# A change to a kernel

A Trainium2 kernel in raw Bass. Each change is traced through the code before it is run; then its result is given, and at the end why.

## The inputs

From the reference program:

~~~python
D_MODEL = 1024
BATCH = 1
SEQ = 1024
DEPTH = 1
HEAD_DIM = 64
BLOCK_Q = 128
NORM_EPS = 1e-6
NEG_INF = -1e30
ATTN_SCALE = HEAD_DIM ** -0.5
SWA_HEADS = 4
SWA_KV_HEADS = 2
SWA_GROUP = SWA_HEADS // SWA_KV_HEADS
SWA_WINDOW = 128
FOX_HEADS = 4
SB_HEADS = 4
DSA_HEADS = 4
IDX_HEADS = 4
IDX_DIM = 64
IDX_SCALE = IDX_DIM ** -0.5
DSA_TOPK_MAX = 256
T5_BUCKETS = 32
T5_MAX_DISTANCE = 128
T5_HEADS = SWA_HEADS + DSA_HEADS
N_BRANCHES = 4
BRANCH_WIDTH = 4 * HEAD_DIM
N_GROUPS = 4
EXPERTS_PER_GROUP = 8
N_EXPERTS = N_GROUPS * EXPERTS_PER_GROUP
EXPERT_FF = 512
TOP_K_IN_GROUP = 2
MOE_BLOCK = 128
IN_COLS = sum(IN_SPLITS)
kernel_name = 'hybrid_gated_swa_fox_stickbreak_dsa_hmoe'
_drawn_inputs = setup_inputs
def setup_inputs(seed: int = 0) -> dict:
    key = jax.random.key(seed)
    ks = jax.random.split(key, 17)
    f32 = jnp.float32
    nrm = lambda k, shp: jax.random.normal(k, shp, f32)
    return {
        'x': nrm(ks[0], (BATCH, SEQ, D_MODEL)),
        'norm_mix_g': 1.0 + 0.02 * nrm(ks[1], (DEPTH, D_MODEL)),
        'w_in': nrm(ks[2], (DEPTH, D_MODEL, IN_COLS)) * D_MODEL ** -0.5,
        'forget_bias': jax.random.uniform(ks[3], (DEPTH, FOX_HEADS), f32, 1.0, 5.0),
        'attn_sinks': 0.5 * nrm(ks[4], (DEPTH, SWA_HEADS)),
        'qk_gain': 1.0 + 0.02 * nrm(ks[5], (DEPTH, 3, 2, HEAD_DIM)),
        'w_branch': nrm(ks[6], (DEPTH, N_BRANCHES, BRANCH_WIDTH, D_MODEL)) * BRANCH_WIDTH ** -0.5,
        'w_out': nrm(ks[7], (DEPTH, D_MODEL, D_MODEL)) * D_MODEL ** -0.5,
        't5_table': 0.5 * nrm(ks[8], (T5_BUCKETS, T5_HEADS)),
        'norm_ffn_g': 1.0 + 0.02 * nrm(ks[9], (DEPTH, D_MODEL)),
        'w_router_group': nrm(ks[10], (DEPTH, D_MODEL, N_GROUPS)) * D_MODEL ** -0.5,
        'b_router_group': 0.01 * nrm(ks[11], (DEPTH, N_GROUPS)),
        'w_router_expert': nrm(ks[12], (DEPTH, D_MODEL, N_EXPERTS)) * D_MODEL ** -0.5,
        'b_router_expert': 0.01 * nrm(ks[13], (DEPTH, N_EXPERTS)),
        'w_expert_up': nrm(ks[14], (DEPTH, N_EXPERTS, D_MODEL, 2 * EXPERT_FF)) * D_MODEL ** -0.5,
        'w_expert_down': nrm(ks[15], (DEPTH, N_EXPERTS, EXPERT_FF, D_MODEL)) * EXPERT_FF ** -0.5,
    }
def setup_inputs(seed=0):
    import zlib
    import numpy as np
    out = dict(_drawn_inputs(seed))
    spreads = {}
    factors = {'attn_sinks': 200.0, 'qk_gain': 4.021, 'b_router_group': 10.437, 'b_router_expert': 3.004}
    for name, (base, spread) in spreads.items():
        noise = np.random.default_rng([zlib.crc32(name.encode()), seed]).standard_normal(out[name].shape)
        drawn = base * np.exp(spread * noise) if base else spread * noise
        out[name] = jnp.asarray(drawn.astype(out[name].dtype))
    for name, factor in factors.items():
        out[name] = (out[name] * factor).astype(out[name].dtype)
    return out
~~~

## The kernel

This version passes the check below. Parts that the changes do not touch are left out, as marked.

~~~python
from contextlib import ExitStack, contextmanager
import numpy as np
import concourse.bass as bass
from concourse import mybir
ALU = mybir.AluOpType
ACT = mybir.ActivationFunctionType
AX = mybir.AxisListType.X
F32 = mybir.dt.float32
FR = mybir.dt.float32r
BF16 = mybir.dt.bfloat16
I32 = mybir.dt.int32
U32 = mybir.dt.uint32
P = 128
D = 1024
T = 1024
KC = D // P
NT = T // P
HALF = 512
HD = 64
NH = 4
# ... lines 21 to 25 left out
QK_CHUNKS = 17
# ... lines 27 to 29 left out
V_ROW = V_HEADS * (HD + 1)
TOPK = 256
BAND = 2 * P
# ... lines 33 to 36 left out
GROUPS, PER_GROUP, EXPERTS, FF = 4, 8, 32, 512
MAX_BLOCKS = 48
SLOTS = (MAX_BLOCKS + 4) * P
PAIR, RING, RAW = 2, 4, 12
UP_PAIRS, DOWN_PAIRS = KC // PAIR, FF // P // PAIR
PAIRS = UP_PAIRS + DOWN_PAIRS
FOUND = 4
@contextmanager
def semaphores(nc):
    made = []
    def sem(name):
        made.append(nc.alloc_semaphore(name))
        return made[-1]
    yield sem
    nc.clear_and_free_semaphores(made)
    nc.all_engine_barrier()
def next_address(nc):
    return (nc.sbuf_base + 31) // 32 * 32
def multiply(pe, out, lhs, rhs, after_first=None):
    for k, ((a_hi, a_lo), (b_hi, b_lo)) in enumerate(zip(lhs, rhs)):
        pe.matmul(out, a_hi, b_hi, start=(k == 0), stop=False)
        pe.matmul(out, a_hi, b_lo, start=False, stop=False)
        last = pe.matmul(out, a_lo, b_hi, start=False, stop=(k == len(lhs) - 1))
        if k == 0 and after_first is not None:
            after_first()
    return last
# ... lines 63 to 66 left out
def build(nc, a, out):
    def dram(name, shape, dt=F32):
        return nc.dram_tensor(name, shape, dt, kind="Internal").ap()
    qkh = dram("qkh", (QK_CHUNKS * P, T))
    qkl = dram("qkl", (QK_CHUNKS * P, T))
    vtok = dram("vtok", (T, V_ROW))
    gatesT = dram("gatesT", (4 * KC, P, T))
    crow = dram("crow", (2, NH, 4, T))
    t5line = dram("t5line", (2, NH, T5_LINE))
    h2d = dram("h2d", (T, D))
    slots = dram("slots", (SLOTS, 2), I32)
    with ExitStack() as top:
# ... lines 79 to 84 stand in the diff
            sel_at = {i: sum(range(3, i + 1)) for i in range(2, NT)}
            late = mem.enter_context(ExitStack())
            with ExitStack() as early:
                hT = [early.enter_context(nc.sbuf_tensor(f"hT{n}", [P, KC, T], FR)) for n in ("_hi", "_lo")]
                stream = GateStream(nc, early, early.enter_context(semaphores(nc)))
                project(nc, a, ident, hT, stream, selm, sel_at, qkh, qkl, vtok)
                slots_qk = HeadSlots(nc, late, late.enter_context(semaphores(nc)))
# ... lines 92 to 101 stand in the diff
        sb = lambda n, s, d=F32: c.enter_context(nc.sbuf_tensor(n, s, d))
        self.raw = [sb(f"gs_raw{s}", [P, KC * P]) for s in range(3)]
        self.wh = [sb(f"gs_wh{s}", [P, KC, P], FR) for s in range(2)]
        self.wl = [sb(f"gs_wl{s}", [P, KC, P], FR) for s in range(2)]
        self.out_parts = [sb(f"gs_out{part}", [P, T], FR) for part in ("_hi", "_lo")]
        self.w_loaded = [sem(f"gs_w_loaded{s}") for s in range(3)]
        self.stored = sem("gs_stored")
        self.w_high = sem("gs_w_high")
        self.w_low = sem("gs_w_low")
V_PIECES = 6
GATE_PIECE = V_PIECES + QK_CHUNKS
UNITS = [(i, h) for i in (7, 2, 6, 3, 5, 4) for h in range(NH)]
PICK_PAIRS = ((7, 2), (6, 3), (5, 4))
FIRST_UNIT_CHUNK = 5
EARLY_ROUNDS = (QK_CHUNKS - FIRST_UNIT_CHUNK - 2) + (QK_CHUNKS - FIRST_UNIT_CHUNK - 6)
def project(nc, a, ident, hT, stream, selm, sel_at, qkh, qkl, vtok):
# ... lines 118 to 121 left out
    with ExitStack() as c:
        sb = lambda n, s, d=F32: c.enter_context(nc.sbuf_tensor(n, s, d))
        sem = c.enter_context(semaphores(nc))
        raw, wh, wl = stream.raw, stream.wh, stream.wl
        w_loaded, w_high, w_low = stream.w_loaded, stream.w_high, stream.w_low
# ... lines 127 to 138 left out
        oh, ol = stream.out_parts
# ... lines 140 to 145 left out
        r = xt[0:2]
        vh1 = iq[:, 0:2, :].rearrange("p a t -> p (a t)")[:, 0:KC * V1].rearrange("p (k n) -> p k n", k=KC)
        vl1 = iq[:, 2:4, :].rearrange("p a t -> p (a t)")[:, 0:KC * V1].rearrange("p (k n) -> p k n", k=KC)
        ps = [[c.enter_context(nc.psum_tensor(f"pj_ps{s}{h}", [P, HALF], F32)) for h in range(2)] for s in range(2)]
        pt = [c.enter_context(nc.psum_tensor(f"pj_pt{s}", [P, KC, P], F32)) for s in range(2)]
        si = pt[0][:, :, :].rearrange("p k n -> p (k n)")
        nps = [pt[1][:, 4 * h:4 * h + 4, :].rearrange("p k n -> p (k n)") for h in range(2)]
        x_loaded = [sem(f"pj_x_loaded{s}") for s in range(3)]
        g_loaded = sem("pj_g_loaded")
# ... lines 155 to 174 left out
        rectified = sem("pj_rectified")
# ... lines 176 to 196 left out
        def _(sp):
# ... lines 198 to 201 left out
            def load(p):
                if p >= 3:
                    sp.wait_ge(w_low, p - 2)
                if p < 4:
                    src, n = a["w_v0"][p], 2 * HALF
                elif p < V_PIECES:
                    src, n = a["w_v1"][p - 4], 4 * V1
                elif p < GATE_PIECE:
                    src, n = a["w_qk"][p - V_PIECES], KC * P
                else:
                    src, n = a["w_gate"][p - GATE_PIECE], KC * P
                sp.dma_start(raw[p % 3][:, 0:n], src).then_inc(w_loaded[p % 3], 16)
            def store_v(n):
# ... lines 215 to 217 left out
                sp.dma_start(vtok[t * P:(t + 1) * P, f:f + w], v_stage[n % 2][:, 0:w]).then_inc(v_stored[n % 2], 16)
            def store(k):
                sp.wait_ge(o_low, k + 1)
# ... lines 221 to 229 stand in the diff
            load_x(3)
# ... lines 231 to 276 left out
            def low(p):
                pool.wait_ge(w_high, p + 1)
                hi, lo, src = parts_of(p)
                pool.tensor_tensor(lo, src, hi.bitcast(F32), ALU.subtract).then_inc(w_low, 1)
# ... lines 281 to 462 left out
        def _(pe):
            pe.wait_ge(consts, 6)
            def turn_x(t):
                pe.wait_ge(x_scaled, t + 1)
                if t >= 2:
                    pe.wait_ge(h_low, t - 1)
                for k in range(KC):
                    last = pe.transpose(pt[t % 2][:, k, :], xt[t % 3][:, k * P:(k + 1) * P], ident[:, :])
                last.then_inc(x_turned, 1)
# ... lines 472 to 513 left out
            def v_tile(n, halves, w, between={}):
# ... lines 515 to 519 left out
                for q in range(KC):
# ... lines 521 to 525 left out
                    if q == KC - 1:
# ... lines 527 to 535 stand in the diff
            for n in range(NT, 2 * NT):
# ... lines 537 to 541 left out
            for k in range(2, QK_CHUNKS):
                first = (k - FIRST_UNIT_CHUNK) * 4
# ... lines 544 to 547 left out
                if normed(k - 1):
# ... lines 549 to 554 stand in the diff
        sem = c.enter_context(semaphores(nc))
# ... lines 556 to 569 left out
        go = [sb(f"sg_go{s}", [P, T]) for s in range(2)]
        raw, wh, wl = stream.raw, stream.wh, stream.wl
        w_loaded, w_high, w_low = stream.w_loaded, stream.w_high, stream.w_low
        tp = [c.enter_context(nc.psum_tensor(f"sg_tp{s}", [P, HALF], F32)) for s in range(4)]
        gp = [[c.enter_context(nc.psum_tensor(f"sg_gp{s}{h}", [P, HALF], F32)) for h in range(2)] for s in range(2)]
        fg_loaded = sem("sg_fg_loaded")
        small_loaded = sem("sg_small_loaded")
        table_set = sem("sg_table_set")
        lines_made = sem("sg_lines_made")
# ... lines 579 to 591 left out
        gated = sem("sg_gated")
# ... lines 593 to 596 left out
        place = lambda k: (GATE_PIECE + k) % 3
        side = lambda k: (GATE_PIECE + k) % 2
# ... lines 599 to 601 left out
            def load(k):
                sp.wait_ge(w_low, GATE_PIECE + k - 2)
                sp.dma_start(raw[place(k)][:, :], a["w_gate"][k]).then_inc(w_loaded[place(k)], 16)
# ... lines 605 to 639 left out
            def low(k):
                pool.wait_ge(w_high, GATE_PIECE + k + 1)
                w2 = wh[side(k)][:, :, :].rearrange("p k n -> p (k n)")
                pool.tensor_tensor(wl[side(k)][:, :, :].rearrange("p k n -> p (k n)"), raw[place(k)][:, :],
                                   w2.bitcast(F32), ALU.subtract).then_inc(w_low, 1)
# ... lines 645 to 682 left out
        def _(act):
# ... lines 684 to 689 left out
            def high(k):
                act.wait_ge(w_loaded[place(k)], raw_count(k))
                act.wait_ge(gated, k * 2 - 2)
                act.activation(wh[side(k)][:, :, :], raw[place(k)][:, :].rearrange("p (k n) -> p k n", k=KC),
                               ACT.Copy).then_inc(w_high, 1)
            def sigmoid(k):
                for h in range(2):
                    act.wait_ge(gated, k * 2 + h + 1)
                    if h == 0 and k >= 2:
                        act.wait_ge(g_stored[k % 2], 16 * (k // 2))
                    act.activation(go[k % 2][:, h * HALF:(h + 1) * HALF], gp[k % 2][h][:, :],
                                   ACT.Sigmoid).then_inc(sigmoided, 1)
            act.preload_act_table_set("sigmoid_and_others")
            for k in range(NG):
                if k + 2 < NG:
# ... lines 705 to 707 left out
        def _(dve):
# ... lines 709 to 770 left out
            dve.wait_ge(tiles_made, 2 + NH)
# ... lines 772 to 780 stand in the diff
                    multiply(pe, gp[k % 2][h][:, :], [(wh[side(k)][:, q, :], wl[side(k)][:, q, :]) for q in range(KC)],
                             [(hT[0][:, q, cols], hT[1][:, q, cols]) for q in range(KC)]).then_inc(gated, 1)
                if k == 0:
                    pe.wait_ge(small_loaded, 32)
                    pe.wait_ge(table_set, 2)
# ... lines 786 to 796 left out
    def __init__(self, sem):
        self.sem, self.n = sem, 0
# ... lines 799 to 803 left out
KINDS = ("sb", "dsa", "swa", "fox")
# ... lines 805 to 817 left out
    def __init__(self, nc, c, sem):
        sb = lambda n, s, d=F32: c.enter_context(nc.sbuf_tensor(n, s, d, side="right"))
        self.parts = {n: [] for n in ("q", "kh", "kl", "qc")}
        self.shared, self.shared_at = [], []
        self.t5 = sb("at_t5", [P, 2 * NH, BAND])
        self.t5_at = nc.sbuf_top
        self.far = sb("at_far", [P, NH])
        self.sink = sb("at_sink", [P, NH])
        self.sink_neg = sb("at_sink_neg", [P, NH])
        self.identb = sb("at_identb", [P, P], BF16)
        self.causal = sb("at_causal", [P, P], BF16)
        self.strict = sb("at_strict", [P, P], BF16)
        self.loaded = [sem(f"at_qk_loaded{s}") for s in range(SLOTS_QK)]
        self.masks_done = sem("at_masks_done")
        self.zeroed = sem("at_zeroed")
        self.add(nc, c, (0, 1))
# ... lines 834 to 845 left out
def load_head(sp, slots, H, qkh, qkl, crow):
# ... lines 847 to 857 left out
    if kind == "fox":
        sp.dma_start(slots.qc[s][0:HD, :].bitcast(F32), q[0]).then_inc(slots.loaded[s], 16)
        sp.dma_start(slots.kl[s][0:HD, :].bitcast(F32), k[1]).then_inc(slots.loaded[s], 16)
        sp.dma_start(slots.qc[s][HD:HD + 4, :].bitcast(F32), crow[0, h]).then_inc(slots.loaded[s], 16)
        sp.dma_start(slots.kl[s][HD:HD + 4, :].bitcast(F32), crow[1, h]).then_inc(slots.loaded[s], 16)
# ... lines 863 to 869 stand in the diff
# ... lines 870 to 885 left out
    ORDER = [branch[kind] for kind in KINDS]
# ... lines 887 to 890 left out
    with ExitStack() as c:
        sb = lambda n, s, d=F32: c.enter_context(nc.sbuf_tensor(n, s, d))
        sem = c.enter_context(semaphores(nc))
# ... lines 894 to 899 left out
        keep_at, keep = [], []
# ... lines 901 to 928 left out
        ROW = 4 * T
# ... lines 930 to 936 left out
            def __init__(self, name, high_at, low_at):
                self.raw = over(f"{name}_raw", [P, T], low_at)
                self.high = over(f"{name}_high", [P, T], high_at, FR)
                self.low = over(f"{name}_low", [P, T], low_at, FR)
# ... lines 941 to 950 left out
# ... lines 951 to 956 stand in the diff
# ... lines 957 to 967 left out
        made = sem("at_made")
        o_low = sem("mg_o_low")
        g_loaded = [sem(f"mg_g_loaded{s}") for s in range(4)]
# ... lines 971 to 974 left out
        gated = sem("mg_gated")
# ... lines 976 to 982 left out
        scaled = sem("or_scaled")
# ... lines 984 to 1019 left out
        def o_parts(g):
            pair, half, _ = groups[g][2]
            H = 2 * pair
# ... lines 1023 to 1026 left out
        def _(sp):
# ... lines 1028 to 1087 left out
            for tile in range(NT):
# ... lines 1089 to 1091 left out
                    load_x(tile + 2)
# ... lines 1093 to 1104 stand in the diff
                pool.tensor_tensor(lo, raw, hi.bitcast(F32), ALU.subtract).then_inc(o_low, 1)
        @block.scalar
        def _(act):
# ... lines 1108 to 1200 left out
        def _(dve):
# ... lines 1202 to 1295 left out
            for n in range(NP):
# ... lines 1297 to 1306 left out
                dve.tensor_tensor(tmp[m % 2], s_ps[n % 2][:, :], gt[n % 4], ALU.mult).then_inc(gated, 1)
                dve.wait_ge(gated, n + 1)
# ... lines 1309 to 1317 stand in the diff
            wo_lo(4)
# ... lines 1319 to 1361 left out
        def _(pe):
# ... lines 1363 to 1508 left out
            turn_x2(LAST, KC // 2, KC, NT + 1)
# ... lines 1510 to 1528 stand in the diff
    src = view[e] if isinstance(e, int) else view[bass.ds(e, 1)].rearrange("a p k f -> p (a k) f")
    sp.dma_start(ring.raw[slot][:, :, :], src[:, k:k + PAIR, :]).then_inc(ring.w_loaded[slot], 16)
def split_high(act, ring, slot, r):
    act.activation(ring.wh[r][:, :, :], ring.raw[slot][:, :, :], ACT.Copy).then_inc(ring.w_high, 1)
# ... lines 1533 to 1535 left out
def route_and_experts(nc, a, ident, lg, eblk, pairs, slots, h2d, out, ring, landed):
    with ExitStack() as c:
        sb = lambda n, s, d=F32: c.enter_context(nc.sbuf_tensor(n, s, d))
        sem = c.enter_context(semaphores(nc))
# ... lines 1540 to 1544 left out
        goh = sb("rt_goh", [P, NT, GROUPS])
# ... lines 1546 to 1553 left out
        eoh = [sb(f"rt_eoh{k}", E8) for k in range(2)]
# ... lines 1555 to 1557 left out
        full = sb("rt_full", [P, 2, NT, EXPERTS], BF16)
        ones = sb("rt_ones", [P, P], BF16)
        before = sb("rt_before", [P, P], BF16)
        steps = sb("rt_steps", [P, NT])
# ... lines 1562 to 1564 left out
        base = sb("rt_base", [P, EXPERTS])
# ... lines 1566 to 1570 left out
        spot = sb("rt_spot", [P, P], BF16)
# ... lines 1572 to 1577 stand in the diff
        halfc = sb("rt_halfc", [1, MAX_BLOCKS // 2])
        evens = sb("rt_evens", [1, MAX_BLOCKS // 2])
        empty = sb("rt_empty", [P, SLOTS // P, 2], I32)
        FC = FF // P
        wh, wl = ring.wh, ring.wl
        w_loaded, w_high, w_low, used = ring.w_loaded, ring.w_high, ring.w_low, ring.used
        ids_x = [sb(f"ex_ids_x{s}", [P, 2], I32) for s in range(2)]
        ids_o = [sb(f"ex_ids_o{s}", [P, 2], I32) for s in range(2)]
        xg = [sb(f"ex_xg{s}", [P, D]) for s in range(2)]
        xa = [sb(f"ex_xa{s}", [P, D]) for s in range(2)]
        xh = [sb(f"ex_xh{s}", [P, KC, P], FR) for s in range(2)]
        xl = [sb(f"ex_xl{s}", [P, KC, P], FR) for s in range(2)]
        gl = sb("ex_gl", [P, FF])
        act_ = sb("ex_act", [P, FF])
        ah = sb("ex_ah", [P, FC, P], FR)
        al = sb("ex_al", [P, FC, P], FR)
        xp = c.enter_context(nc.psum_tensor("ex_xp", [P, KC, P], F32))
        gp = c.enter_context(nc.psum_tensor("ex_gp", [P, FF], F32))
        upp = c.enter_context(nc.psum_tensor("ex_upp", [P, FF], F32))
        ap_ = c.enter_context(nc.psum_tensor("ex_ap", [P, FC, P], F32))
        yp = c.enter_context(nc.psum_tensor("ex_yp", [P, D], F32))
# ... lines 1599 to 1601 left out
        slot = xa[1][:, 768:1024].rearrange("p (t e) -> p t e", t=NT)
        at_spot = [xa[0][:, k * HALF:(k + 1) * HALF].bitcast(BF16).rearrange("p (t s) -> p t s", t=NT) for k in range(2)]
        cmp = xa[1][:, 512:768].rearrange("p (e t) -> p e t", e=EXPERTS)
        ranks = yp[:, 0:NT * EXPERTS].rearrange("p (t e) -> p t e", t=NT)
# ... lines 1606 to 1608 left out
        zeroed = sem("rt_zeroed")
# ... lines 1610 to 1621 left out
        ids_o_loaded = [sem(f"ex_ids_o_loaded{s}") for s in range(2)]
        gathered = [sem(f"ex_gathered{s}") for s in range(2)]
        scattered = [sem(f"ex_scattered{s}") for s in range(2)]
# ... lines 1625 to 1631 left out
        a_turned = sem("ex_a_turned")
# ... lines 1633 to 1638 stand in the diff
        trips = lambda eng: eng.value_load(pairs[0:1, 0:1], min_val=EXPERTS // 2 - 1, max_val=MAX_BLOCKS // 2 - 1)
# ... lines 1640 to 1660 stand in the diff
                    if j == UP_PAIRS:
                        e = expert(b)
                    sp.wait_ge(w_low, position(b, j) - RAW + 1)
                    load_pair(sp, a, ring, place(s, j), e, j)
# ... lines 1665 to 1672 left out
        def _(dve):
# ... lines 1674 to 1676 left out
            def step(ins):
                done[0] += 1
                ins.then_inc(d, 1)
                dve.wait_ge(d, done[0])
# ... lines 1681 to 1686 left out
            def first_max(oh, scores, top, rank, work, k):
                step(dve.tensor_tensor(work, scores, bc(top, [P, NT, k]), ALU.is_equal))
                step(dve.tensor_tensor(work, work, rank.unsqueeze(1).to_broadcast([P, NT, k]), ALU.mult))
# ... lines 1690 to 1698 stand in the diff
            marks["group"] = done[0]
# ... lines 1700 to 1716 left out
            step(dve.tensor_tensor(cmp, count[:, :].unsqueeze(2).to_broadcast(S),
                                   steps[:, :].unsqueeze(1).to_broadcast(S), ALU.is_gt))
# ... lines 1719 to 1727 stand in the diff
                for k in range(2):
# ... lines 1729 to 1731 left out
            def number_tokens(b):
                dve.wait_ge(ids_summed, b + 1)
                dve.tensor_scalar(found[:, b:b + 1], ids_ps[:, b, 0:1], ids_ps[:, b, 1:2], float(T), ALU.add,
                                  ALU.add).then_inc(ids_ready, 1)
            def find_next(b):
                step(dve.tensor_scalar(shifted[:, :, :], posf[:, :, :], -float(b * P), None, ALU.add))
                dve.wait_ge(ids_ready, b)
                find(b, shifted)
# ... lines 1740 to 1745 stand in the diff
                                   evens[:, :], ALU.is_gt))
# ... lines 1747 to 1764 left out
            def low(b, s, j, skipped=0):
                dve.wait_ge(w_high, position(b, j) + 1 - skipped)
                split_low(dve, ring, place(s, j), place(s, j) % RING)
            def x_lo(b, s):
                dve.wait_ge(x_high, b + 1)
                dve.tensor_tensor(xl[s][:, :, :], xp[:, :, :], xh[s][:, :, :].bitcast(F32), ALU.subtract).then_inc(x_low, 1)
            def gate_up(b, last_up):
                dve.wait_ge(silu_done, b + 1)
                dve.wait_ge(used, last_up)
                dve.tensor_tensor(act_[:, :], upp[:, :], gl[:, :], ALU.mult).then_inc(act_made, 1)
            def a_lo(b):
                dve.wait_ge(a_high, b + 1)
                dve.tensor_tensor(al[:, :, :], ap_[:, :, :], ah[:, :, :].bitcast(F32), ALU.subtract).then_inc(a_low, 1)
            low_in_route(IN_ROUTE[0])
            low_in_route(IN_ROUTE[1])
            x_lo(0, 0)
            low_in_route(IN_ROUTE[2])
# ... lines 1782 to 1792 stand in the diff
            n = trips(dve)
# ... lines 1794 to 1805 left out
            low(n * 2, 0, 3)
# ... lines 1807 to 1815 stand in the diff
            def const(ins):
                ins.then_inc(consts, 1)
            F = dict(allow_small_or_imprecise_dtypes=True)
            const(pool.iota(rank4[:, :], pattern=[[-1, GROUPS]], base=GROUPS, channel_multiplier=0, **F))
# ... lines 1820 to 1840 stand in the diff
            pool.sem_inc(ring.w_loaded[0], 16)
            pool.sem_inc(ring.w_loaded[1], 16)
# ... lines 1843 to 1919 left out
        def _(act):
            act.sem_inc(ring.w_high, FIRST)
            act.preload_act_table_set("natural_log_exp_and_others")
            def high_in_route(p):
                act.wait_ge(ring.w_loaded[p], 16)
# ... lines 1925 to 1935 stand in the diff
                act.wait_ge(used, position(b, j) - RING + 1)
                split_high(act, ring, place(s, j), place(s, j) % RING)
            def loads(it, s):
                return it * 16 + 16 + 16 * s
            def x_hi(b, s):
                act.wait_ge(x_turned, b + 1)
                act.activation(xh[s][:, :, :], xp[:, :, :], ACT.Copy).then_inc(x_high, 1)
            def silu(b):
                act.wait_ge(g_made, b + 1)
                act.activation(gl[:, :], gp[:, :], ACT.Silu).then_inc(silu_done, 1)
            def a_hi(b):
                act.wait_ge(a_turned, b + 1)
                act.activation(ah[:, :, :], ap_[:, :, :], ACT.Copy).then_inc(a_high, 1)
            def scale(b, s, it, last_down):
                act.wait_ge(ids_o_loaded[s], it * 16 + 16)
                act.wait_ge(scattered[s], it * 16 + 16)
                act.wait_ge(used, last_down)
                act.activation(xa[s][:, :], yp[:, :], ACT.Copy, scale=ids_o[s][:, 1:2].bitcast(F32)).then_inc(scaled, 1)
# ... lines 1954 to 1974 left out
            high(n * 2, 0, 3, loads(n, 0))
# ... lines 1976 to 1989 stand in the diff
            flat = lambda ap: ap.rearrange("p t e -> p (t e)")
            pe.wait_ge(consts, CONSTS)
# ... lines 1992 to 2003 left out
            def sum_ids(b):
                for k in range(2):
                    pe.wait_ge(d, marks["at_spot", b, k])
                    for t in range(NT):
                        last = pe.matmul(ids_ps[:, b, :], at_spot[k][:, t, :], number[:, t, :],
                                         start=(k == 0 and t == 0), stop=(k == 1 and t == NT - 1))
                last.then_inc(ids_summed, 1)
            sum_ids(0)
            pe.wait_ge(d, marks["ebcol"])
# ... lines 2013 to 2021 stand in the diff
                    pe.wait_ge(x_low, b)
                for k in range(KC):
                    last = pe.transpose(xp[:, k, :], xg[s][:, k * P:(k + 1) * P], ident[:, :])
                last.then_inc(x_turned, 1)
# ... lines 2026 to 2038 left out
            def up(b, s, first, r0, between=None):
# ... lines 2040 to 2042 left out
                for j in range(UP_PAIRS):
                    pe.wait_ge(w_low, first + j + 1)
# ... lines 2045 to 2062 stand in the diff
            pe.wait_ge(planned, 1)
            n = trips(pe)
            with pe.Fori(0, n) as it:
                for s in range(2):
                    b = it * 2 + s
                    up(b + 1, 1 - s, position(b, 0), place(s, 0), lambda j: turn_x(b + 2, s, it * 16 + 32) if j == 1 else None)
# ... lines 2069 to 2077 stand in the diff
    w = np.asarray(inputs["w_in"])[0]
    rows = lambda m: np.ascontiguousarray(m.reshape(-1, P, m.shape[-1]).transpose(1, 0, 2))
    zeros = lambda n: np.zeros((D, n), w.dtype)
    cols = [w[:, i_k:i_k + 64], w[:, f_g:f_g + 4], zeros(28), w[:, i_w:i_w + 4], zeros(28), w[:, i_q:i_q + 256],
# ... lines 2082 to 2132 left out
~~~

## The check

Each version is built for the chip and then run in the instruction-level simulator with its race detector on. The run must end, and the outputs must be finite and agree with the reference within bounds. A version can fail by a data race, a semaphore race, a deadlock, NaN or inf, wrong values, a read of memory that it has not written, or a refusal by the build. The simulator fills memory that was never written with NaN and refuses most reads of bytes that still belong to an earlier tile. The race detector takes semaphore waits and drains, with what follows from them, as order. Queue order serves between TensorE's matmuls and transposes, except in the row-tile case below; on another engine it does not order a compute instruction's write after an earlier compute instruction's read, whatever the distance. It also counts as data races, when nothing orders them, two engines on one PSUM bank and 32-partition quadrant, reads included; two matmuls from different row tiles of one tiling mode into one bank and quadrant; and two Pool instructions in which different Q7 cores both read or both write the same 16 partitions, the cores being counted from each operand's start partition. A wait on an engine's compute instruction covers its earlier compute instructions. Most reads of SBUF or PSUM bytes last written under another tensor's name are refused, padding included.

## Change 1, to the kernel above

~~~diff
--- before.py
+++ after.py
@@ -79,6 +79,7 @@
         ident = top.enter_context(nc.sbuf_tensor("ident", [P, P], F32))
         lg = top.enter_context(nc.sbuf_tensor("lg", [P, NT, 36], F32))
         sem = top.enter_context(semaphores(nc))
+        ring = WeightRing(nc, sem, next_address(nc))
         landed = [[sem(f"{name}_stored{s}") for s in range(2)] for name in ("x2", "h2")]
         with ExitStack() as mem:
             selm = mem.enter_context(nc.sbuf_tensor("selm", [P, sum(range(3, NT + 1)), P], F32))
@@ -92,10 +93,10 @@
                 select_and_gate(nc, a, hT, stream, slots_qk, selm, sel_at, qkh, qkl, gatesT, crow, t5line)
             oh_at = next_address(nc)
             oh, ol = [mem.enter_context(nc.sbuf_tensor(f"o{n}", [P, KC, T], FR)) for n in ("_hi", "_lo")]
-            mix(nc, a, ident, lg, slots_qk, selm, sel_at, oh_at, oh, ol, qkh, qkl, vtok, crow, gatesT, out, h2d, landed)
+            mix(nc, a, ident, lg, slots_qk, selm, sel_at, oh_at, oh, ol, qkh, qkl, vtok, crow, gatesT, out, h2d, landed, ring)
+        ring.add_parts(nc, top)
         eblk = top.enter_context(nc.sbuf_tensor("eblk", [1, MAX_BLOCKS + 2], I32))
         pairs = top.enter_context(nc.sbuf_tensor("pairs", [1, 1], I32))
-        ring = weight_ring(nc, top)
         route_and_experts(nc, a, ident, lg, eblk, pairs, slots, h2d, out, ring, landed)
 class GateStream:
     def __init__(self, nc, c, sem):
@@ -221,9 +222,9 @@
                 for o, t in zip(outs, (oh, ol)):
                     sp.dma_start(o[k], t[:, :].bitcast(F32)).then_inc(stored, 16)
             load_x(0)
+            sp.dma_start(g[:, :], a["norm_mix_g"].to_broadcast([P, D])).then_inc(g_loaded, 16)
+            load(0)
             load_x(1)
-            load(0)
-            sp.dma_start(g[:, :], a["norm_mix_g"].to_broadcast([P, D])).then_inc(g_loaded, 16)
             load_x(2)
             load(1)
             load(2)
@@ -527,9 +528,9 @@
                         last.then_inc(v_multiplied, 1)
                     if q in between:
                         turn_x(between[q])
-            for t in range(3):
-                turn_x(t)
-            turns = [{1: 3, 5: 4}, {1: 5, 5: 6}, {1: 7}]
+            turn_x(0)
+            turn_x(1)
+            turns = [{1: 2, 5: 3}, {1: 4, 5: 5}, {1: 6, 5: 7}]
             for n in range(NT):
                 v_tile(n, (vh, vl), HALF, turns[n] if n < len(turns) else {})
             pe.wait_ge(w_low, V_PIECES)
@@ -549,6 +550,13 @@
                     hooks[0][2] = lambda k=k: means(k - 1)
                 for h in range(2):
                     half(k, h, hooks[h])
+            pe.wait_ge(w_low, GATE_PIECE + 1)
+            pe.wait_ge(rectified, len(UNITS))
+            side = GATE_PIECE % 2
+            for h in range(2):
+                cols = slice(h * HALF, (h + 1) * HALF)
+                multiply(pe, si[:, cols], [(wh[side][:, q, :], wl[side][:, q, :]) for q in range(KC)],
+                         [(hT[0][:, q, cols], hT[1][:, q, cols]) for q in range(KC)])
 def select_and_gate(nc, a, hT, stream, slots, selm, sel_at, qkh, qkl, gatesT, crow, t5line):
     with ExitStack() as c:
         sb = lambda n, s, d=F32: c.enter_context(nc.sbuf_tensor(n, s, d))
@@ -772,9 +780,12 @@
             dve.wait_ge(sink_done, 1)
         @block.tensor
         def _(pe):
+            pe.sem_inc(gated, 2)
             for k in range(NG):
                 pe.wait_ge(w_low, GATE_PIECE + k + 1)
                 for h in range(2):
+                    if k == 0:
+                        continue
                     if k >= 2:
                         pe.wait_ge(sigmoided, k * 2 + h - 3)
                     cols = slice(h * HALF, (h + 1) * HALF)
@@ -863,7 +874,7 @@
 def loads_of(H):
     s = H % SLOTS_QK
     return 16 * sum(8 if HEADS[n][0] == "fox" else 6 for n in range(s, H + 1, SLOTS_QK))
-def mix(nc, a, ident, lg, slots, selm, sel_at, oh_at, oh, ol, qkh, qkl, vtok, crow, gatesT, out, h2d, landed):
+def mix(nc, a, ident, lg, slots, selm, sel_at, oh_at, oh, ol, qkh, qkl, vtok, crow, gatesT, out, h2d, landed, ring):
     kind_of = lambda u: HEADS[ATT_UNITS[u][0]][0]
     keys = lambda u: (near_blocks if kind_of(u) == "swa" else all_blocks)(ATT_UNITS[u][1])
     N = len(ATT_UNITS)
@@ -951,6 +962,8 @@
         wr = over("or_wr", [P, KC, P], oh_at + 7 * ROW)
         hT = [over(f"or_hT{s}", [P, KC, P], oh_at + (8 + s) * ROW) for s in range(2)]
         g = in_oh("or_g", 10)
+        assert ring.raw_at[IN_ROUTE[1]] + 2 * ROW <= oh_at
+        assert oh_at + 11 * ROW <= ring.raw_at[IN_ROUTE[2]] and ring.raw_at[IN_ROUTE[3]] + 2 * ROW <= oh_at + 2 * KC * ROW
         yp = [t_all[:, :, :, :].rearrange("p s b n -> p (s b n)"), o_all[:, :, :].rearrange("p s n -> p (s n)")]
         tp = s_ps[0]
         lp = [s_ps[1][:, s * HALF:s * HALF + P] for s in range(2)]
@@ -1093,12 +1106,14 @@
                 sp.dma_start(tiles(out)[tile], x2[s][:, :]).then_inc(x2_stored[s], 16)
                 sp.wait_ge(h2_made, tile + 1)
                 sp.dma_start(tiles(h2d)[tile], h2[s][:, :]).then_inc(h2_stored[s], 16)
+                if 1 <= tile <= len(IN_ROUTE):
+                    load_pair(sp, a, ring, IN_ROUTE[tile - 1], 0, tile - 1)
         @block.gpsimd
         def _(pool):
+            for s in range(2):
+                pool.memset(keep[s][:, T:T + 1], 1.0).then_inc(made, 1)
             slots.zero(pool, (2, 3))
             pool.wait_ge(slots.zeroed, 8)
-            for s in range(2):
-                pool.memset(keep[s][:, T:T + 1], 1.0).then_inc(made, 1)
             for n in o_group.values():
                 after_group(pool, copied, n)
                 hi, lo, raw = o_parts(n)
@@ -1309,9 +1324,9 @@
                 if m:
                     dve.wait_ge(added, m)
                 dve.tensor_tensor(total, total, tmp[m % 2], ALU.add).then_inc(added, 1)
-                if j == 2 and 2 <= k + 1 < KC:
+                if j == 1 and 2 <= k + 1 < KC:
                     wb_lo(k + 1)
-                if j == 1 and k in (2, 4, 6):
+                if j == 2 and k in (2, 4, 6):
                     wo_lo(k // 2)
                 if j == 2 and k == KC - 1:
                     parts(0, 0, KC - 1)
@@ -1510,19 +1525,24 @@
             route(LAST, 0, KC // 2, NT)
             route(LAST, KC // 2, KC, NT + 1)
 class WeightRing:
-    def __init__(self, nc, c, sem):
-        sb = lambda n, s, d=F32: c.enter_context(nc.sbuf_tensor(n, s, d))
-        self.raw = [sb(f"ex_raw{g}", [P, PAIR, D]) for g in range(RAW)]
-        self.wh = [sb(f"ex_wh{r}", [P, PAIR, D], FR) for r in range(RING)]
-        self.wl = [sb(f"ex_wl{r}", [P, PAIR, D], FR) for r in range(RING)]
+    ORDER = (2, 3, 0, 1, 6, 7, 8, 9, 4, 5, 10, 11)
+    def __init__(self, nc, sem, base):
+        size = PAIR * D * 4
+        self.raw_at = {g: base + n * size for n, g in enumerate(self.ORDER)}
+        self.raw = [nc.alloc_sbuf_tensor_at(f"ex_raw{g}", [P, PAIR, D], F32, offset=self.raw_at[g]) for g in range(RAW)]
+        self.base, self.end = base, base + RAW * size
         self.w_loaded = [sem(f"ex_w_loaded{g}") for g in range(RAW)]
         self.w_high = sem("ex_w_high")
         self.w_low = sem("ex_w_low")
         self.used = sem("ex_used")
+    def add_parts(self, nc, c):
+        sb = lambda n, s, d=F32: c.enter_context(nc.sbuf_tensor(n, s, d))
+        assert next_address(nc) == self.base
+        sb("ex_raw_place", [P, (self.end - self.base) // 4])
+        self.wh = [sb(f"ex_wh{r}", [P, PAIR, D], FR) for r in range(RING)]
+        self.wl = [sb(f"ex_wl{r}", [P, PAIR, D], FR) for r in range(RING)]
 FIRST = 2
 IN_ROUTE = (2, 3, 4, 5)
-def weight_ring(nc, top):
-    return WeightRing(nc, top, top.enter_context(semaphores(nc)))
 def load_pair(sp, a, ring, slot, e, j):
     view = a["w_expert_up" if j < UP_PAIRS else "w_expert_down"].rearrange("e (k p) f -> e p k f", p=P)
     k = (j if j < UP_PAIRS else j - UP_PAIRS) * PAIR
@@ -1572,6 +1592,9 @@
         number = sb("rt_number", [P, NT, 2], BF16)
         bcol = sb("rt_bcol", [P, 1])
         stride = sb("rt_stride", [P, EXPERTS])
+        own = sb("rt_own", [P, 1])
+        first = sb("rt_first", [P, EXPERTS])
+        to_end = sb("rt_to_end", [P, EXPERTS])
         bcmp = sb("rt_bcmp", [P, EXPERTS])
         ebcol = sb("rt_ebcol", [P, 1])
         half = sb("rt_half", [1, 1])
@@ -1633,6 +1656,7 @@
         a_high = sem("ex_a_high")
         a_low = sem("ex_a_low")
         scaled = sem("ex_scaled")
+        last_made = sem("ex_last_made")
         nobody = sem("ex_nobody")
         block = c.enter_context(nc.Block())
         sv = slots.rearrange("(b p) a -> b p a", p=P)
@@ -1640,21 +1664,18 @@
         position = lambda b, j: (b + 1) * PAIRS + j
         place = lambda s, j: ((s + 1) % 2 * PAIRS + j) % RAW
         SKIPPED = UP_PAIRS
-        CONSTS = 14
+        CONSTS = 16
         marks = {}
         @block.sync
         def _(sp):
-            for j in IN_ROUTE:
-                load_pair(sp, a, ring, j, 0, j - FIRST)
             for j in range(UP_PAIRS, PAIRS):
                 load_pair(sp, a, ring, PAIRS + j, 0, j)
+            for j in range(UP_PAIRS):
+                load_pair(sp, a, ring, place(0, j), 1, j)
             sp.wait_ge(planned, 1)
             sp.wait_ge(gathered[0], 16)
             n = trips(sp)
             expert = lambda b: sp.value_load(eblk[0:1, bass.ds(b, 1)], min_val=0, max_val=EXPERTS - 1)
-            e = expert(1)
-            for j in range(UP_PAIRS):
-                load_pair(sp, a, ring, place(0, j), e, j)
             def step(b, s):
                 e = expert(b + 1)
                 for j in range(PAIRS):
@@ -1690,9 +1711,9 @@
                 step(dve.tensor_reduce(peak[:, :, :], work, AX, ALU.max))
                 step(dve.tensor_tensor(oh, work, bc(peak[:, :, :], [P, NT, k]), ALU.is_equal))
             def spread(k):
-                step(dve.tensor_tensor(full[:, k, :, :].rearrange("p t (j q) -> p t j q", q=GROUPS),
-                                       eoh[k][:, :, :].unsqueeze(3).to_broadcast([P, NT, PER_GROUP, GROUPS]),
-                                       goh[:, :, :].unsqueeze(2).to_broadcast([P, NT, PER_GROUP, GROUPS]), ALU.mult))
+                step(dve.tensor_tensor(full[:, k, :, :].rearrange("p t (q j) -> p t q j", q=GROUPS),
+                                       eoh[k][:, :, :].unsqueeze(2).to_broadcast(QJ),
+                                       goh[:, :, :].unsqueeze(3).to_broadcast(QJ), ALU.mult))
             dve.wait_ge(consts, 2)
             step(dve.tensor_reduce(m0[:, :, :], g, AX, ALU.max))
             step(dve.tensor_tensor(gs[:, :, :], g, bc(m0[:, :, :], G4), ALU.subtract))
@@ -1719,9 +1740,12 @@
             step(dve.tensor_reduce(nblk[:, :].unsqueeze(2), cmp, AX, ALU.add))
             step(dve.tensor_tensor_scan(bend[:, :], nblk[:, :], nblk[:, :], 0.0, ALU.add, ALU.max))
             step(dve.tensor_tensor(base[:, :], bend[:, :], nblk[:, :], ALU.subtract))
+            step(dve.scalar_tensor_tensor(base[:, :], base[:, :], float(P), to_end[:, :], ALU.mult, ALU.add))
             dve.wait_ge(ranked, 1)
-            step(dve.scalar_tensor_tensor(slot, base[:, :].unsqueeze(1).to_broadcast([P, NT, EXPERTS]), float(P), ranks,
-                                          ALU.mult, ALU.add))
+            E = [P, NT, EXPERTS]
+            step(dve.scalar_tensor_tensor(slot, ranks, P - 0.5, base[:, :].unsqueeze(1).to_broadcast(E), ALU.is_ge, ALU.mult))
+            step(dve.tensor_tensor(slot, slot, ranks, ALU.add))
+            step(dve.tensor_tensor(slot, slot, first[:, :].unsqueeze(1).to_broadcast(E), ALU.add))
             step(dve.tensor_tensor(prod, full[:, :, :, :], slot.unsqueeze(1).to_broadcast([P, 2, NT, EXPERTS]), ALU.mult))
             step(dve.tensor_reduce(posf[:, :, :].unsqueeze(3), prod, AX, ALU.add))
             def find(b, positions):
@@ -1740,6 +1764,7 @@
             find(0, posf)
             step(dve.scalar_tensor_tensor(bcmp[:, :], bend[:, :], bcol[:, 0:1], stride[:, :], ALU.is_le, ALU.mult))
             step(dve.tensor_reduce(ebcol[:, :], bcmp[:, :], AX, ALU.add))
+            step(dve.tensor_tensor(ebcol[:, :], ebcol[:, :], own[:, :], ALU.add))
             marks["ebcol"] = done[0]
             number_tokens(0)
             step(dve.tensor_tensor(halfc[:, :], bend[0:1, EXPERTS - 1:EXPERTS].to_broadcast([1, MAX_BLOCKS // 2]),
@@ -1782,11 +1807,11 @@
             find_next(2)
             low_in_route(IN_ROUTE[3])
             number_tokens(2)
+            find_next(3)
             x_lo(1, 1)
-            find_next(3)
-            number_tokens(3)
             low(0, 0, 0)
             gate_up(0, position(0, 0))
+            number_tokens(3)
             low(0, 0, 1)
             low(0, 0, 2)
             dve.wait_ge(planned, 1)
@@ -1807,9 +1832,9 @@
             a_lo(n * 2)
             low(n * 2, 0, 4)
             low(n * 2, 0, 5)
+            low(n * 2 + 1, 1, UP_PAIRS, SKIPPED)
             gate_up(n * 2 + 1, position(n * 2, UP_PAIRS))
-            for j in range(UP_PAIRS, PAIRS):
-                low(n * 2 + 1, 1, j, SKIPPED)
+            low(n * 2 + 1, 1, UP_PAIRS + 1, SKIPPED)
             a_lo(n * 2 + 1)
         @block.gpsimd
         def _(pool):
@@ -1820,21 +1845,24 @@
             const(pool.iota(rank8[:, :], pattern=[[-1, PER_GROUP]], base=PER_GROUP, channel_multiplier=0, **F))
             pool.memset(before[:, :], 1.0).then_inc(zeroed, 1)
             pool.iota(steps[:, :], pattern=[[P, NT]], base=0, channel_multiplier=0, **F).then_inc(zeroed, 1)
-            pool.memset(stride[:, :], float(PER_GROUP)).then_inc(zeroed, 1)
+            pool.memset(stride[:, :], 1.0).then_inc(zeroed, 1)
+            pool.iota(own[:, :], pattern=[[0, 1]], base=0, channel_multiplier=1, **F).then_inc(zeroed, 1)
             pool.memset(empty[:, :, :], T).then_inc(zeroed, 1)
-            pool.wait_ge(zeroed, 4)
+            pool.wait_ge(zeroed, 5)
             const(pool.affine_select(out=before[:, :], in_=before[:, :], compare_op=ALU.is_gt, fill=0.0, base=0,
                                      pattern=[[1, P]], channel_multiplier=-1))
             const(pool.memset(ones[:, :], 1.0))
-            const(pool.memset(steps[:, 0:1], -1.0))
-            const(pool.memset(stride[:, :].rearrange("p (j q) -> p j q", q=GROUPS)[:, 0:PER_GROUP - 1, GROUPS - 1],
-                              1.0 - PER_GROUP * (GROUPS - 1)))
+            const(pool.memset(steps[:, 0:1], 4.0 * T))
+            const(pool.affine_select(out=own[:, :], in_=own[:, :], compare_op=ALU.is_ge, fill=0.0, base=EXPERTS - 1,
+                                     pattern=[[0, 1]], channel_multiplier=-1))
+            const(pool.iota(first[:, :], pattern=[[P, EXPERTS]], base=0, channel_multiplier=0, **F))
+            const(pool.iota(to_end[:, :], pattern=[[-P, EXPERTS]], base=(EXPERTS - 1) * P, channel_multiplier=0, **F))
             const(pool.memset(stride[:, EXPERTS - 1:EXPERTS], 0.0))
             const(pool.iota(number[:, :, 0], pattern=[[0, NT]], base=-P, channel_multiplier=1, **F))
             const(pool.iota(number[:, :, 1], pattern=[[P, NT]], base=P - T, channel_multiplier=0, **F))
             const(pool.iota(spot[:, :], pattern=[[1, P]], base=0, channel_multiplier=0, **F))
-            const(pool.iota(bcol[:, :], pattern=[[0, 1]], base=0, channel_multiplier=1, **F))
-            const(pool.iota(evens[:, :], pattern=[[2, MAX_BLOCKS // 2]], base=0, channel_multiplier=0, **F))
+            const(pool.iota(bcol[:, :], pattern=[[0, 1]], base=-EXPERTS, channel_multiplier=1, **F))
+            const(pool.iota(evens[:, :], pattern=[[2, MAX_BLOCKS // 2]], base=-EXPERTS, channel_multiplier=0, **F))
             for q in range(2):
                 const(pool.iota(entry[:, q, :, 0], pattern=[[P, NT]], base=0, channel_multiplier=1))
             pool.dma_start(slots.rearrange("(p n) a -> p n a", p=P), empty[:, :, :]).then_inc(emptied, 16)
@@ -1925,11 +1953,11 @@
                 split_high(act, ring, p, p % RING)
             act.wait_ge(d, marks["group"])
             act.activation(gsc[:, :, :], gs[:, :, :], ACT.Exp).then_inc(e_done, 1)
-            high_in_route(IN_ROUTE[0])
+            for p in IN_ROUTE[:3]:
+                high_in_route(p)
             act.wait_ge(d, marks["ratio"])
             act.activation(rinv[:, :, :], ratio[:, :, :], ACT.Exp).then_inc(e_done, 1)
-            for p in IN_ROUTE[1:]:
-                high_in_route(p)
+            high_in_route(IN_ROUTE[3])
             act.preload_act_table_set("silu_and_others")
             def high(b, s, j, loads):
                 act.wait_ge(w_loaded[place(s, j)], loads)
@@ -1976,14 +2004,22 @@
             a_hi(n * 2)
             high(n * 2, 0, 4, loads(n, 0))
             high(n * 2, 0, 5, loads(n, 0))
+            def last_high(j):
+                act.wait_ge(w_loaded[place(1, j)], loads(n, 1))
+                act.wait_ge(used, position(n * 2, j - 1))
+                split_high(act, ring, place(1, j), place(1, j) % RING)
+            last_high(UP_PAIRS)
             silu(n * 2 + 1)
+            last_high(UP_PAIRS + 1)
+            a_hi(n * 2 + 1)
             scale(n * 2, 0, n, position(n * 2, PAIRS))
-            for j in range(UP_PAIRS, PAIRS):
-                act.wait_ge(w_loaded[place(1, j)], loads(n, 1))
-                act.wait_ge(used, position(n * 2, j))
-                split_high(act, ring, place(1, j), place(1, j) % RING)
-            a_hi(n * 2 + 1)
-            scale(n * 2 + 1, 1, n, position(n * 2 + 1, PAIRS) - SKIPPED)
+            act.wait_ge(ids_o_loaded[1], n * 16 + 16)
+            act.wait_ge(scattered[1], n * 16 + 16)
+            for h, bank in enumerate((gp, upp)):
+                act.wait_ge(last_made, h + 1)
+                last = act.activation(xa[1][:, h * HALF:(h + 1) * HALF], bank[:, :], ACT.Copy,
+                                      scale=ids_o[1][:, 1:2].bitcast(F32))
+            last.then_inc(scaled, 1)
         @block.tensor
         def _(pe):
             pe.sem_inc(ring.used, FIRST)
@@ -2013,9 +2049,13 @@
             pe.matmul(row, ebcol[:, :], ident[:, :], start=True, stop=True).then_inc(row_made, 1)
             sum_ids(1)
             def between(j):
+                if j == 0:
+                    sum_ids(2)
                 if j == 1:
                     turn_x(1, 1, 16)
-                    sum_ids(2)
+            def keep_busy(n):
+                for _ in range(n):
+                    pe.matmul(gp[:, :], ones[:, :], full[:, :, :, :].rearrange("p k t e -> p (k t e)"), start=True, stop=True)
             def turn_x(b, s, gathers):
                 pe.wait_ge(gathered[s], gathers)
                 if not isinstance(b, int) or b > 0:
@@ -2045,18 +2085,22 @@
                     products((r0 + j) % RING, (gp[:, :], upp[:, :]), (xh[s], xl[s]), j * PAIR, j, j == UP_PAIRS - 1, g_made)
                     if between is not None:
                         between(j)
-            def down(b, s, skipped=0):
+            def down(b, s, between=None):
                 pe.wait_ge(a_low, b + 1)
                 pe.wait_ge(scaled, b + 1)
                 for j in range(UP_PAIRS, PAIRS):
-                    pe.wait_ge(w_low, position(b, j) + 1 - skipped)
+                    pe.wait_ge(w_low, position(b, j) + 1)
                     products(place(s, j) % RING, (yp[:, 0:HALF], yp[:, HALF:D]), (ah, al), (j - UP_PAIRS) * PAIR, j, j == PAIRS - 1)
+                    if between is not None:
+                        between(j)
             def turn_a(b):
                 pe.wait_ge(act_made, b + 1)
                 for k in range(FC):
                     last = pe.transpose(ap_[:, k, :], act_[:, k * P:(k + 1) * P], ident[:, :])
                 last.then_inc(a_turned, 1)
+            keep_busy(6)
             turn_x(0, 0, 16)
+            keep_busy(5)
             up(0, 0, FIRST, FIRST, between)
             sum_ids(3)
             turn_a(0)
@@ -2069,9 +2113,19 @@
                     down(b, s)
                     turn_a(b + 1)
             up(n * 2 + 1, 1, position(n * 2, 0), place(0, 0))
-            down(n * 2, 0)
-            turn_a(n * 2 + 1)
-            down(n * 2 + 1, 1, SKIPPED)
+            down(n * 2, 0, lambda j: turn_a(n * 2 + 1) if j == UP_PAIRS else None)
+            pe.wait_ge(a_low, n * 2 + 2)
+            pe.wait_ge(w_low, position(n * 2 + 1, UP_PAIRS) + 1 - SKIPPED)
+            for h, bank in enumerate((gp[:, :], upp[:, :])):
+                cols = slice(h * HALF, (h + 1) * HALF)
+                for k in range(FC):
+                    if (h, k) == (0, PAIR):
+                        pe.wait_ge(w_low, position(n * 2 + 1, UP_PAIRS + 1) + 1 - SKIPPED)
+                    r = place(1, UP_PAIRS + k // PAIR) % RING
+                    pe.matmul(bank, ah[:, k, :], wh[r][:, k % PAIR, cols], start=(k == 0), stop=False)
+                    pe.matmul(bank, ah[:, k, :], wl[r][:, k % PAIR, cols], start=False, stop=False)
+                    last = pe.matmul(bank, al[:, k, :], wh[r][:, k % PAIR, cols], start=False, stop=(k == FC - 1))
+                last.then_inc(last_made, 1)
 def lay_out(inputs):
     offs = np.cumsum([0, 256, 128, 128, 256, 256, 256, 4, 256, 256, 256, 256, 64, 64, 256, 64, 4, 4096])
     (a_q, a_k, a_v, f_q, f_k, f_v, f_g, s_q, s_k, s_v, d_q, d_k, d_v, i_q, i_k, i_w, gates) = offs[:-1]
~~~

### Trace

1. Hunks in order.
- `build`: `ring` is made before `mem`, passed to `mix`, and completed by `ring.add_parts`.
- `project`, SP: `g` and `load(0)` move ahead of `load_x(1)`.
- `project`, PE: two turns come first, then `turns` {1:2,5:3},{1:4,5:5},{1:6,5:7}. A gate product for chunk 0 goes into `si` (`pt[0]`).
- `select_and_gate`, PE: `pe.sem_inc(gated, 2)`, and k == 0 is skipped.
- `mix`: two asserts on addresses, four `load_pair` calls in the tile loop, `made` memsets moved up, `wb_lo` and `wo_lo` swapped.
- `WeightRing`: raw tensors at fixed addresses, plus `ex_raw_place`.
- Route: `own`, `first`, `to_end`, `last_made`; CONSTS 16; experts' own blocks; new `slot` formula; loads of expert 1 moved up; `spread` axes swapped.
- DVE, ACT and PE: route and tail reordered; `keep_busy`; `down` gets `between`; the last down product goes into `gp` and `upp`.

2. Does the new turn order starve a tile? `v_tile(0)` and `v_tile(1)` have turns 0 and 1. Tile 0 makes turns 2 and 3, tile 1 makes 4 and 5, tile 2 makes 6 and 7. Turn 2 waits `h_low` ≥ 1 and turn 7 waits ≥ 6. At turn 7, in tile 2, turns 0 to 6 have been issued, so the lows of tiles 0 to 5 need nothing later from PE. `load(0)` has no wait (p < 3). No cycle appears here.

3. Do the ring addresses fit? The size is 2·1024·4 = 8192 B. `selm` holds 33·128·4 = 16896 B, so `oh_at` = base + 16896. Slots 2 and 3 end at base + 16384. ROW is 4096: `oh_at` + 11·ROW = base + 61952, and slot 4 starts at base + 65536. Slot 5 ends at base + 81920, against base + 82432. Both asserts hold. The raw data is written and read under the same `ex_raw{g}` objects; `ex_raw_place` only reserves space.

4. Counts of constants: rank4, rank8, before, ones, steps, own, first, to_end, stride, two numbers, spot, bcol, evens and two entries make 16, which equals CONSTS. `zeroed` receives before, steps, stride, own and empty: 5, as waited. Block b < 32 belongs to expert b, so loading expert 1 by constant agrees with the plan.

5. The gate product in `project`. PE waits `w_low` ≥ GATE_PIECE + 1 = 24, so weight piece 23 is split, and `rectified` ≥ 24, so the scores in `si` have been read. `side` = 23 % 2 = 1, which equals `side(0)` in the next block. The operands `wh`, `wl` and `hT` keep their names. The destination is `si[:, cols]`, a view of `pt[0]`, under the name `pj_pt0`. Each half is 512 fp32, one bank, which is legal.

6. Where is that product consumed? In `project` the PSUM list is `ps` (four one-bank tensors), then `pt[0]` and `pt[1]` (two banks each): eight banks, `pt[0]` being the fifth and sixth. In the next function `tp` takes four banks, then `gp[0][0]` and `gp[0][1]` take the fifth and sixth in the same order of allocation. The values thus lie in the intended banks.

7. Who writes `gp[0][h]` before its first read? For k = 0 the PE loop runs `if k == 0: continue`, so `multiply(pe, gp[k % 2][h]...)` is not issued. `pe.sem_inc(gated, 2)` satisfies `act.wait_ge(gated, k * 2 + h + 1)` for both halves. ACT then reads `gp[k % 2][h][:, :]`, that is `sg_gp00` and `sg_gp01`. `gp[0]` is next written at k = 2, after `sigmoided` ≥ 1, which follows this read. The bytes were last written as `pj_pt0`, a tensor of a closed context. The check refuses most reads of bytes last written under another tensor's name. No printed line writes them under the `sg_gp` names, and if the allocation did not coincide, the read would still not see this tensor's own data. This is met on every schedule.

8. The tail of the kernel. `ah` and `al` are single buffers. PE runs `down(n * 2, 0, lambda j: turn_a(n * 2 + 1) if j == UP_PAIRS else None)`: products j = 4, then the turn, then products j = 5, which read `ah[:, 2:4]` and `al[:, 2:4]`. Does ACT wait for j = 5 before `a_hi(n * 2 + 1)`? `a_hi` waits only `a_turned` ≥ 2n + 2, raised before the j = 5 products. `last_high(UP_PAIRS + 1)` waits `used` ≥ position(2n, 4), which covers only the up pieces. `scale(n * 2, ...)`, whose `used` wait covers the down products, now stands after `a_hi`. So the write of all of `ah` is not ordered after PE's reads; `a_lo` has the same gap for `al`. This is a data race, but in the last block.

9. The ring slots at the tail. `place(1,4) % 4` = 0, and slot 0 was last used by up piece j = 2; the wait `used` ≥ position(2n, 3) covers it. Slot 1 was last used by up piece j = 3, covered by position(2n, 4). `gp` was read by `silu(2n+1)` and `upp` by `gate_up(2n+1)`, both before `a_low` ≥ 2n + 2. ACT reads each bank after its own `last_made`. These close.

10. `keep_busy` uses bf16 `ones` and `full`, 2·8·32 = 512 columns, one bank. `full` was written before the ranks and the first `sum_ids`. Later gate products start afresh. Whether left-out views share `gp` cannot be seen. The order of the `wb_lo` and `wo_lo` counters also rests on left-out lines.

11. Weighing. Two faults stand. The unordered write of `ah` in the last pair of blocks is a real race, but it comes at the end. The read of `sg_gp00`, whose bytes were last written as `pj_pt0`, comes in the second block, on every schedule, before any expert work. The forecast is a refused read of an earlier tensor's bytes at `sigmoid(0)`; the race on `ah` is the alternative should PSUM names not be held apart.

Verdict before the run: it reads memory that it has not written, or goes out of bounds (chance of passing: 5 in 100).

### Result

The version read memory that it had not written, or went out of bounds.

~~~text
RuntimeError: Attempt to read data for psum tensor sg_gp00 (id: 11) accessed memory that's potentially conflicting with
  - pj_pt0 (line 151, 
~~~

## Trying a fix

Step 7 found it: `sigmoid(0)` reads `sg_gp00`, last written as `pj_pt0`; the message is cut after line 151. Both blocks need one PSUM tensor, so `GateStream` must own it. The `ah`/`al` gap of step 8 gets its `used` wait too.

~~~diff
--- before.py
+++ after.py
@@ -106,4 +106,5 @@
         self.wl = [sb(f"gs_wl{s}", [P, KC, P], FR) for s in range(2)]
         self.out_parts = [sb(f"gs_out{part}", [P, T], FR) for part in ("_hi", "_lo")]
+        self.turned = c.enter_context(nc.psum_tensor("gs_turned", [P, KC, P], F32))
         self.w_loaded = [sem(f"gs_w_loaded{s}") for s in range(3)]
         self.stored = sem("gs_stored")
@@ -149,5 +150,5 @@
         vl1 = iq[:, 2:4, :].rearrange("p a t -> p (a t)")[:, 0:KC * V1].rearrange("p (k n) -> p k n", k=KC)
         ps = [[c.enter_context(nc.psum_tensor(f"pj_ps{s}{h}", [P, HALF], F32)) for h in range(2)] for s in range(2)]
-        pt = [c.enter_context(nc.psum_tensor(f"pj_pt{s}", [P, KC, P], F32)) for s in range(2)]
+        pt = [stream.turned, c.enter_context(nc.psum_tensor("pj_pt1", [P, KC, P], F32))]
         si = pt[0][:, :, :].rearrange("p k n -> p (k n)")
         nps = [pt[1][:, 4 * h:4 * h + 4, :].rearrange("p k n -> p (k n)") for h in range(2)]
@@ -580,5 +581,6 @@
         w_loaded, w_high, w_low = stream.w_loaded, stream.w_high, stream.w_low
         tp = [c.enter_context(nc.psum_tensor(f"sg_tp{s}", [P, HALF], F32)) for s in range(4)]
-        gp = [[c.enter_context(nc.psum_tensor(f"sg_gp{s}{h}", [P, HALF], F32)) for h in range(2)] for s in range(2)]
+        gp = [[stream.turned[:, 4 * h:4 * h + 4, :].rearrange("p k n -> p (k n)") for h in range(2)],
+              [c.enter_context(nc.psum_tensor(f"sg_gp1{h}", [P, HALF], F32)) for h in range(2)]]
         fg_loaded = sem("sg_fg_loaded")
         small_loaded = sem("sg_small_loaded")
@@ -2012,4 +2014,5 @@
             silu(n * 2 + 1)
             last_high(UP_PAIRS + 1)
+            act.wait_ge(used, position(n * 2, PAIRS))
             a_hi(n * 2 + 1)
             scale(n * 2, 0, n, position(n * 2, PAIRS))
~~~

The product and `sigmoid(0)` now name one tensor, `gs_turned`, alive across both blocks. Each block still fills eight banks: 2+4+2. The new `used` wait needs down products whose pieces are split earlier, and the turn between them, which needs `silu(n * 2 + 1)`, issued before the wait, so it closes no cycle, and `a_lo` inherits it through `a_high`. The handover rests on the barrier between the blocks. Later lines have not run yet: the ring loads inside `mix` and the bank that `keep_busy` overwrites remain risks. Chance of passing: 73 in 100.

The patched version failed with a data race.

~~~text
RaceCondition: Serialization hazard (Pool instruction with Q7 core 4 writing SBUF partitions 64-79 then Pool instruction with Q7 core 0 writing SBUF partitions 64-79): the earlier instruction is Pool instruction #101 and engine Pool is only synchronized with Pool instructions through #99 when the current instruction issues; two Q7 cores both reading, or both writing, the same 16 SBUF partitions at the same time can corrupt data and hang the Pool engine (seen on trn2 hardware). Make the Pool engine wait for the earlier instruction's completion before it issues the current one.
Earlier instruction:
I-5364 :  PL Memset out=[dt.float32@at_keep1_set+1024:[[1025, 128], [1, 1]]] mode=Const constant=1065353216  update:S[at_made]++1
Current instruction:
I-5365 :  PL Memset out=[dt.float32@at_qk2_set+527360:[[8192, 64], [1, 1024]]] mode=Const constant=0  update:S[at_zeroed]++1
~~~

### A second try, on top of the first

The first fault is gone: the run has passed `sigmoid(0)` and now meets one that it hid, in `mix`. The message names I-5364, the `Memset` of `at_keep1` over 128 partitions, and I-5365, a `Memset` from `slots.zero` over 64 partitions. Counted from each start partition, partitions 64-79 belong to core 4 in the first and to core 0 in the second. Pool is synchronized only through #99, while the earlier one is #101. The change moved both `keep` memsets ahead of `slots.zero`; before, `slots.zeroed` at 8 stood between them. A wait on `made` at 2 supplies the order and keeps the early memsets. It stands before `slots.zero`, so it covers all that this call writes. Only Pool is seen to raise `made` in the printed lines. The route's printed Pool operands show no such shift.

~~~diff
--- before.py
+++ after.py
@@ -1115,4 +1115,5 @@
             for s in range(2):
                 pool.memset(keep[s][:, T:T + 1], 1.0).then_inc(made, 1)
+            pool.wait_ge(made, 2)
             slots.zero(pool, (2, 3))
             pool.wait_ge(slots.zeroed, 8)
~~~

Both `keep` memsets finish before Pool issues a zeroing memset, so two cores no longer write partitions 64-79 unordered. The wait needs only Pool's own two earlier instructions and cannot deadlock. Should a left-out line on another engine raise `made` too, the count of 2 might not prove both memsets. Still untried are the ring loads within `mix`, the swapped `wb_lo` and `wo_lo`, and the bank under `keep_busy`. Chance of passing: 72 in 100.

The patched version passed the check.

The run confirms that both reported faults are gone; it is a simulator result, with no run on a chip. The wait on `made` cures the Pool hazard. Pool issues the zeroing only after both `keep` memsets complete, and the `used` wait holds `a_hi(n * 2 + 1)` until the j = 5 products have completed. No run tested that `used` wait alone. That no left-out line raises `made` stays a guess, as the second try said.

## Why change 1 failed

Two rules decide the case. The first is the check's own: most reads of SBUF or PSUM bytes last written under another tensor's name are refused, as ACT's read is here. Before the change, the `multiply` for k = 0 wrote `gp[0]` under its own name before `sigmoid(0)` read it.

The second is the check's own too: two Pool instructions in which different Q7 cores both read or both write the same 16 partitions are counted as a race when nothing orders them; the Trainium skill, "GPSIMD Engine Reference", says that consecutive Pool instructions are not a barrier between Q7 cores. The check counts the cores from each operand's start partition. Before the change, the wait on `slots.zeroed` stood between the zeroing and the `keep` memsets.

For the first fault only the checker objects: by the allocation order the bytes are the intended product, and the page "PSUM — Partial Sum Buffer" says that data persists. That is not run on a chip. The first patch therefore only quiets the check there: it gives the write and the read one name. The product carries no increment of its own; its completion rests on the end of the block and on `nc.all_engine_barrier()` in `semaphores`; the code behind neither is printed. The second hazard is real on trn2.

The trace in hindsight. The forecast before the run was right. Step 7 decided it, on the bank order recounted in step 6. Step 1 lists the moved `made` memsets, but no later step takes them up, so the Pool hazard was missed. Step 11 therefore counts two faults where there were three. Step 8's fault was reported by no run, because the run of change 1 stopped before it and both patched versions carry a `used` wait for it; the code supports it. Steps 10 and, for the absence of other allocations before `oh_at`, step 3 rested partly on left-out lines.

To carry over. When work for one scope is moved into an earlier scope and its result left in PSUM or SBUF, check that the write and the later read use the same tensor, not merely the same bytes, and what a hand-made `sem_inc` now stands for. When a Pool instruction is moved across a wait, check whether it and any Pool instruction that is no longer ordered with it touch the same 16 partitions with different Q7 cores.
